# A change to a kernel

A Trainium2 kernel in raw Bass. Each change is traced through the code before it is run; then its result is given, and at the end why.

## The inputs

From the reference program:

~~~python
D_MODEL = 1024
BATCH = 1
SEQ = 512
DEPTH = 1
DEC_BATCH = 1
DEC_SEQ = 32
PAST_LEN = 1024
CHUNK = 64
D_MIX = D_MODEL
D_MLSTM = D_MIX // 2
D_RET = D_MIX - D_MLSTM
H_M = 4
H_R = 4
DH_M = D_MLSTM // H_M
DH_R = D_RET // H_R
D_FF = ((8 * D_MODEL // 3 + 255) // 256) * 256
D_IN = 4 * D_MLSTM + 4 * D_RET + 2 * H_M
ROPE_BASE = 10000.0
EPS = 1e-6
GN_EPS = 1e-5
LOG_GAMMA = np.log(1.0 - 2.0 ** (-5.0 - np.arange(H_R))).astype(np.float32)
kernel_name = "hymba_mlstm_retention_macaron_stream_step"
_drawn_inputs = setup_inputs
def setup_inputs(seed: int = 0) -> dict:
    key = jax.random.key(seed)
    ks = jax.random.split(key, 24)
    nrm = jax.random.normal
    gain = lambda k, d: 1.0 + 0.02 * nrm(k, (DEPTH, d), jnp.float32)
    b_gates = jnp.concatenate([
        0.1 * nrm(ks[10], (DEPTH, H_M), jnp.float32),
        jnp.linspace(3.0, 6.0, H_M, dtype=jnp.float32)[None, :] + 0.1 * nrm(ks[11], (DEPTH, H_M), jnp.float32)], axis=-1)
    return {
        "x_prompt": nrm(ks[0], (BATCH, SEQ, D_MODEL), jnp.float32),
        "x_sample": nrm(ks[1], (DEC_BATCH, DEC_SEQ, D_MODEL), jnp.float32),
        "state_mlstm_C": 0.1 * nrm(ks[2], (DEPTH, DEC_BATCH, H_M, DH_M, DH_M), jnp.float32),
        "state_mlstm_n": 0.1 * nrm(ks[3], (DEPTH, DEC_BATCH, H_M, DH_M), jnp.float32),
        "state_mlstm_m": 0.5 * nrm(ks[4], (DEPTH, DEC_BATCH, H_M), jnp.float32),
        "state_ret_R": 0.1 * nrm(ks[5], (DEPTH, DEC_BATCH, H_R, DH_R, DH_R), jnp.float32),
        "g_ffn1": gain(ks[6], D_MODEL),
        "w_ffn1_gate": nrm(ks[7], (DEPTH, D_MODEL, D_FF), jnp.float32) * D_MODEL ** -0.5,
        "w_ffn1_up": nrm(ks[8], (DEPTH, D_MODEL, D_FF), jnp.float32) * D_MODEL ** -0.5,
        "w_ffn1_down": nrm(ks[9], (DEPTH, D_FF, D_MODEL), jnp.float32) * D_FF ** -0.5,
        "g_mix": gain(ks[12], D_MODEL),
        "w_in": nrm(ks[13], (DEPTH, D_MODEL, D_IN), jnp.float32) * D_MODEL ** -0.5,
        "b_gates": b_gates,
        "g_gn_mlstm": gain(ks[14], D_MLSTM),
        "g_gn_ret": gain(ks[15], D_RET),
        "w_out": nrm(ks[16], (DEPTH, D_MIX, D_MODEL), jnp.float32) * D_MIX ** -0.5,
        "g_ffn2": gain(ks[17], D_MODEL),
        "w_ffn2_gate": nrm(ks[18], (DEPTH, D_MODEL, D_FF), jnp.float32) * D_MODEL ** -0.5,
        "w_ffn2_up": nrm(ks[19], (DEPTH, D_MODEL, D_FF), jnp.float32) * D_MODEL ** -0.5,
        "w_ffn2_down": nrm(ks[20], (DEPTH, D_FF, D_MODEL), jnp.float32) * D_FF ** -0.5,
        "g_final": 1.0 + 0.02 * nrm(ks[21], (D_MODEL,), jnp.float32),
    }
def setup_inputs(seed=0):
    import zlib
    import numpy as np
    out = dict(_drawn_inputs(seed))
    spreads = {}
    factors = {'g_ffn1': 3.336, 'g_gn_mlstm': 8.0, 'g_gn_ret': 7.545, 'g_ffn2': 8.0, 'g_final': 2.743}
    for name, (base, spread) in spreads.items():
        noise = np.random.default_rng([zlib.crc32(name.encode()), seed]).standard_normal(out[name].shape)
        drawn = base * np.exp(spread * noise) if base else spread * noise
        out[name] = __import__('jax').numpy.asarray(drawn.astype(out[name].dtype))
    for name, factor in factors.items():
        out[name] = (out[name] * factor).astype(out[name].dtype)
    return out
~~~

## The kernel

This version passes the check below. Parts that the changes do not touch are left out, as marked.

~~~python
from contextlib import ExitStack
import numpy as np
import concourse.bass as bass
from concourse import mybir
ALU = mybir.AluOpType
ACT = mybir.ActivationFunctionType
F32 = mybir.dt.float32
F32R = mybir.dt.float32r
P = 128
H = 4
EPS = 1e-6
GN_EPS = 1e-5
PAST_LEN = 1024
ROPE_BASE = 10000.0
LOG_GAMMA = np.log(1.0 - 2.0 ** (-5.0 - np.arange(H))).astype(np.float32)
def shape_tables(tp, ts):
# ... lines 17 to 25 left out
    scale = np.float32(P ** -0.5)
    decay = [np.where(diff >= 0, np.exp(lg * np.maximum(diff, 0)), 0).astype(np.float32) * scale for lg in LOG_GAMMA]
    cross = [np.broadcast_to(np.exp(lg * (idx + 1)), (P, P)) for lg in LOG_GAMMA]
    tail = np.stack([np.exp(lg * (P - 1 - idx)) * scale for lg in LOG_GAMMA], 1)
    tail_s = np.stack([np.exp(lg * np.maximum(ts - 1 - idx, 0)) * scale for lg in LOG_GAMMA], 1)
    cols = [np.concatenate([cos, cos]), np.concatenate([sin, -sin]), *decay, *cross, tail, tail_s]
    table = np.ascontiguousarray(np.concatenate(cols, axis=1).astype(np.float32))
    assert table.shape == (P, 2 * t + 8 * P + 8)
    return table
def hybrid_trunk_step(nc, x_prompt, x_sample, state_mlstm_C, state_mlstm_n, state_mlstm_m, state_ret_R,
# ... lines 36 to 39 left out
    TP, D = x_prompt.shape[1], x_prompt.shape[2]
    TS = x_sample.shape[1]
    T = TP + TS
# ... lines 43 to 46 left out
    NC = TP // P
    CH = [slice(c * P, (c + 1) * P) for c in range(NC)] + [slice(TP, T)]
    V1 = P + 1
    assert D == 8 * P and T % 2 == 0 and TH <= 512 and TP == 512 and TS == 32
# ... lines 51 to 98 left out
    STEPS = NP + 2 * DOWNS
# ... lines 100 to 108 left out
        return next(c for c in range(3) if p in PAIRS[c])
# ... lines 110 to 115 left out
    STEP_DOWN = PAIRS[0].stop - 1
# ... lines 117 to 143 left out
    with ExitStack() as ctx:
        at = {"next": -(-nc.sbuf_base // 32) * 32}
        def sb(name, shape, dt=F32):
            handle = nc.alloc_sbuf_tensor_at(name, shape, dt, offset=at["next"])
            at["next"] += -(-int(np.prod(shape[1:])) * 4 // 32) * 32
            return handle
# ... lines 150 to 158 left out
        sq_sum, ident = sum_ident[:, 0:T], sum_ident[:, T:T + P]
# ... lines 160 to 208 left out
        at["next"] = h_region + (STD // 2) * 2 * BLOCKS * TH * 4
        x_hat = sb("x_hat", [P, DT, T])
        x_sum = sb("x_sum", [P, 2, KH, TH])
        gate_s = sb("gate_s", [P, T])
        gate_r = sb("gate_r", [P, T])
        assert at["next"] <= h_op_end
        at["next"] = h_region
        h_raw = sb("h_raw", [P, GROUPS, 2, BLOCKS, TH])
        at["next"] = h_region
        h_hi = sb("h_hi", [P, FIRST_TILES, T], F32R)
        h_lo_region = at["next"]
        h_lo = sb("h_lo", [P, FIRST_TILES, T], F32R)
        assert at["next"] <= h_region + (STD // 2) * 2 * BLOCKS * TH * 4
        at["next"] = h_lo_region
        h_plain = sb("h_plain", [P, FIRST_TILES, T])
        at["next"] = stage_region
        y_hi_m = sb("y_hi_m", [P, H, T], F32R)
        y_lo_m = sb("y_lo_m", [P, H, T], F32R)
        y_ret_region = at["next"]
        y_hi_r = sb("y_hi_r", [P, H, T], F32R)
        y_lo_r = sb("y_lo_r", [P, H, T], F32R)
        y_ret_end = at["next"]
        at["next"] = y_ret_region
        rows = sb("rows", [H, 5, T])
        row_cols = sb("row_cols", [64, T])
# ... lines 234 to 240 stand in the diff
        state_in = sb("state_in", [P, 2 * H, V1])
        state_p = sb("state_p", [P, 2 * H, V1])
        state_s = sb("state_s", [P, 2 * H, V1])
        chain = sb("chain", [P, NC - 1, V1])
        mlstm_only = at["next"]
        weights_arg = sb("weights_arg", [P, T])
        weights = sb("weights", [P, T])
        gate_copy = weights[0:32 + H, :]
        at["next"] = mlstm_only
        rot = sb("rot", [P, 2, T])
        past = sb("past", [P, T])
        q_past = sq_sum
        score_tail = sb("score_tail", [P, T + (NC + 1) * P])
        scores = score_tail[:, 0:T]
        k_tail = score_tail[:, T:T + (NC + 1) * P].rearrange("p (c d) -> p c d", d=P)
        v_tok = sb("v_tok", [P, NC + 1, V1])
        o_tok = sb("o_tok", [P, NC + 1, P])
        gate_act_region = at["next"]
        gate_act = sb("gate_act", [P, T])
        y_f = sb("y_f", [P, T])
        after_y_f = at["next"]
        at["next"] = gate_act_region
        bm_split = sb("bm_split", [H, 2, T], F32R)
# ... lines 264 to 275 stand in the diff
        assert at["next"] <= nc.sbuf_usable_end, (at["next"], nc.sbuf_usable_end, ffn_end, mixer_end)
        I_ROW, F_ROW, E_ROW, LF_ROW, M_ROW = range(5)
        B_ROW, BM_ROW = F_ROW, E_ROW
        M_PREV, M_OUT = 4, 9
        ACT_CHUNKS = (NC - 1, NC)
        COS, SIN, DECAY, CROSS = 0, T, 2 * T, 2 * T + H * P
        TAIL, TAIL_S = CROSS + H * P, CROSS + H * P + H
        row_copy = nc.dram_tensor("row_copy", (H, T), F32, kind="Internal").ap()
        dense = [ctx.enter_context(nc.psum_tensor(f"dense{n}", [P, 2, 512], F32)) for n in range(2)]
        X = ctx.enter_context(nc.psum_tensor("core_banks", [P, 4, 512], F32))
        def bank_of(t):
            for first in T_STD:
                if 0 <= t - first < 2 * STD:
                    return (dense[0], dense[1], X[:, 2:4, :])[(t - first) % 3]
            return dense[(t - (t > T_OUT + 2)) % 2]
        def mixed(c, cols=slice(0, P)):
            b, o = (2, c) if c < 3 else (3, c - 3)
            return X[0:P if c < NC else TS, b, o * V1 + cols.start:o * V1 + cols.stop]
        def out_tile(j):
            return X[:, 2:4, :] if j == 2 else bank_of(T_OUT + j)
        def turned_sample(j):
            d = j // 2
            return (dense[d % 2][0:TS, 1, 0:P] if j % 2 else X[0:TS, d % 2, 0:P])
        def last_turn(c, j):
            m = j - (DT - 2)
            if c == NC:
                return X[0:TS, 1 - m, (2 + m) * P:(3 + m) * P]
            a = 2 * (c % 2) + m
            bank = X[:, 2, :] if c < 2 else X[:, 3, :] if m else dense[1][:, 1, :]
            return bank[:, a * P:(a + 1) * P]
        def end_square(j):
            return sq_sum if j == 0 else rstd[:, :] if j in (DT - 4, DT - 1) else sq[:, :]
        def final_sum(c):
            return dense[0][0:P if c < NC else TS, 0 if c < 2 else 1, c:c + 1]
# ... lines 310 to 315 stand in the diff
            return flat[:, a:a + P]
        def y_hi(kt):
            return (y_hi_m if kt < H else y_hi_r)[:, kt % H, :]
        def y_lo(kt):
            return (y_lo_m if kt < H else y_lo_r)[:, kt % H, :]
        def block_of(buf, n, o):
            q = (2 * (U_DOWN[n] % 4) + o) % 8
            return buf[:, q // 2, KH * (q % 2):KH * (q % 2) + KH, :]
        def source_area(e, a, slots):
            part = w_raw[:, RAW_OF[a // 2], KH * (a % 2):KH * (a % 2 + slots), :] if e else w_src[:, a:a + slots, :, :]
            return part.rearrange("p k m -> p (k m)") if e else part.rearrange("p s k m -> p (s k m)")
        def both_sides(e, o):
            return source_area(e, 2 * SIDES[o][0], 2).rearrange("p (k w) -> p k w", w=2 * P)
        def source(e, o):
            if o in SIDES:
                m = SIDES[o][1]
                return both_sides(e, o)[:, :, m * P:(m + 1) * P]
            return source_area(e, ALONE[o], 1).rearrange("p (k m) -> p k m", m=P)
        def unit_raw(s):
            return in_first[:, :, :] if s == U_IN else w_raw[:, s % RAW, 0:k_tiles(s), :]
        def pair_banks(e):
            return dense[e][:, 0, 0:TH], dense[e][:, 1, 0:TH], X[:, e, 0:TH]
        def x_op(early, late, o):
            return early[:, o, :, :] if o < 3 else late[:, o - 3, :, :]
        def x_source(o):
# ... lines 341 to 400 left out
        table_loaded = sem("table_loaded")
        mixer_consts = sem("mixer_consts")
# ... lines 403 to 426 left out
        mixed_done = sem("mixed_done")
# ... lines 428 to 469 left out
        def chained(eng, s):
            count = [0]
            def link(ins):
                count[0] += 1
                ins.then_inc(s, 1)
                eng.wait_ge(s, count[0])
            return link
# ... lines 477 to 485 left out
        def _(sp):
            def load_x(c):
                if c == NC - 1:
                    sp.dma_start(x_tok[:, c, 0:D // 2], x_prompt[0, CH[c], 0:D // 2]).then_inc(x_loaded[c], 16)
                    sp.dma_start(x_tok[:, c, D // 2:D], x_prompt[0, CH[c], D // 2:D]).then_inc(x_end_loaded, 16)
                elif c < NC:
                    sp.dma_start(x_tok[:, c, :], x_prompt[0, CH[c], :]).then_inc(x_loaded[c], 16)
# ... lines 493 to 518 left out
            def load_blocks(n, g, quarter):
                e, first, second = g % 2, STEPS * n, STEPS * n + STEP_DOWN + 1
                blocks = ((1, both_sides(e, 1), quarter(0, 0, 2)), (4, source(e, 4), quarter(0, 1)),
                          (5, both_sides(e, 5), quarter(1, 0, 2)))
                for o, out, view in blocks:
                    if g == first:
                        sp.wait_ge(unit_done, U_STD[n] + 1)
                    elif g == first + 1:
# ... lines 527 to 563 left out
            for h in range(2 * H):
# ... lines 565 to 567 left out
                if h == 0:
                    sp.wait_ge(product_done, BLOCKS * STEPS)
                    sp.dma_start(table[:, :], tables[:, :]).then_inc(table_loaded, 16)
# ... lines 571 to 590 left out
            for c in (0, 1, 2, 3, NC):
                sp.wait_ge(y_done[c], Y_PARTS[c])
                if c < NC:
                    sp.dma_start(y_prompt[0, CH[c], :], y_tok[:, c, :]).then_inc(stored, 16)
# ... lines 595 to 598 left out
        def _(pe):
# ... lines 600 to 631 left out
            def norm_sums_of(n):
# ... lines 633 to 636 left out
                else:
                    pe.wait_ge(x_rstd_ready, 1)
                    out = whole(X[:, 0:2, :])
                    for c in range(NC + 1):
                        n_c = P if c < NC else TS
                        last = nc.tensor.transpose(out[:, CH[c]], x_rstd[0:n_c, c:c + 1].broadcast_to([n_c, P]), ident[0:n_c, 0:n_c])
# ... lines 643 to 827 left out
            def turn_out(j):
# ... lines 829 to 831 left out
                for c in range(NC):
                    nc.tensor.transpose(X[:, 2 + j % 2, CH[c]], x_gain[:, j % 2, CH[c]], ident[:, :])
                nc.tensor.transpose(turned_sample(j), x_gain[:, j % 2, TP:T], ident[:, :]).then_inc(out_turned, 1)
            def turn_last(step):
                pe.wait_ge(x_gained, DT - 2 + step + 2)
                pe.wait_ge(out_taken, DT - 2)
                for j in ((DT - 2, DT - 1), (DT - 1,), (DT - 2,))[step]:
                    for c in END_CHUNKS[min(step, 1)]:
                        last = nc.tensor.transpose(last_turn(c, j), x_gain[:, j % 2, CH[c]], ident[:, :])
                last.then_inc(out_turned, 1)
            def sum_last(step):
                pe.wait_ge(last_summed, step + 1)
                for c in END_CHUNKS[step]:
                    last = nc.tensor.matmul(final_sum(c), sq_last[:, 0, CH[c]], ones[:, 0:1], start=True, stop=True)
                last.then_inc(final_sums, 1)
            def turn_dummies(n):
                for _ in range(n):
                    nc.tensor.transpose(X[:, 1, 0:P], ident[:, :], ident[:, :])
# ... lines 850 to 853 left out
            for c, half in X_PIECES:
                if (c, half) == (2, 0):
                    pe.wait_ge(gains_loaded, 16 * 6)
                    nc.tensor.transpose(X[:, 3, 0:5 * DT], gain_rows[:, :], ident[0:5 * DT, 0:5 * DT]).then_inc(gains_moved, 1)
                pe.wait_ge(x_end_loaded if (c, half) == (NC - 1, 1) else x_loaded[c], 16)
                if c == NC:
                    for j in range(SAMPLE_TURNS):
                        last = nc.tensor.transpose(X[:, 2, j * P:(j + 1) * P], x_tok[:, c, j * P:(j + 1) * P], ident[:, :])
                else:
                    if c >= 2:
                        pe.wait_ge(x_taken, X_BY_DVE.index((c - 2, half)) + 1)
                    for k in range(DT // 2):
                        j = half * DT // 2 + k
                        last = nc.tensor.transpose(dense[c % 2][:, half, k * P:(k + 1) * P], x_tok[:, c, j * P:(j + 1) * P],
                                                   ident[:, :])
                last.then_inc(x_moved, 1)
            pe.wait_ge(picks_ready, 1)
            pe.wait_ge(x_summed, X_ORDER.index(NC) + 1)
            nc.tensor.matmul(X[0:TS, 0, 0:1], sample_pick[:, :], x_sums[:, NC:NC + 1], start=True, stop=True)\
                .then_inc(sample_summed, 1)
            turn_dummies(KEEP_WARM)
            ffn(0, 0)
            def p(h, what, cols):
                return projected(h, what)[:, cols]
            def step_scores(h):
                if h >= H:
                    pe.wait_ge(rotated, 2 * (h - H) + 2)
                pe.wait_ge(evicted, T_IN + 4 * h + 3)
                if h:
                    pe.wait_ge(normed, h)
                    pe.wait_ge(normed_act, h)
                else:
# ... lines 886 to 899 stand in the diff
                pe.wait_ge(scores_weighted, h + 1)
                pe.wait_ge(v_ready, h + 1)
                for c in range(NC + 1):
                    b, o = (0, c) if c < 3 else (1, c - 3)
                    last = nc.tensor.matmul(X[:, b, o * V1:(o + 1) * V1], k_tail[:, c, :], v_tok[:, c, :],
                                            start=True, stop=True)
                last.then_inc(updates_done, 1)
            def step_mix(h):
                pe.wait_ge(states_ready, h + 1)
                pe.wait_ge(q_past_ready, h + 1)
                if h == 0:
                    pe.wait_ge(state_loaded, 16 * (2 + H))
                for c in range(NC + 1):
                    b, o = (2, c) if c < 3 else (3, c - 3)
                    out = X[:, b, o * V1:(o + 1) * V1]
                    block = slice(c * P, (c + 1) * P)
                    last = nc.tensor.matmul(out, score_tail[:, block], v_tok[:, c, :], start=True, stop=c == 0)
                    if c:
                        state = chain[:, c - 1, :] if c < NC else state_in[:, h, :]
                        last = nc.tensor.matmul(out, sum_ident[:, block], state, start=False, stop=True)
                last.then_inc(mixed_done, 1)
            def step_turn(h):
                pe.wait_ge(normed, h + 1)
                pe.wait_ge(normed_act, h + 1)
                flat = X[:, 0:2, :].rearrange("p a b -> p (a b)")
                for c in range(NC):
                    nc.tensor.transpose(flat[:, CH[c]], o_tok[:, c, :], ident[:, :])
                nc.tensor.transpose(flat[:, TP:TP + P], o_tok[:, NC, :], ident[:, :]).then_inc(turned, 1)
            def first_rows():
                pe.wait_ge(gate_cols_ready, 1)
                pe.wait_ge(bm_split_ready, 1)
                for out, cols in ((X[:, 2, :], slice(0, TP)), (X[:, 3, 0:TS], slice(TP, T))):
# ... lines 932 to 934 left out
            def gate_columns():
                pe.wait_ge(gate_rows_ready, 1)
                for c in range(NC):
                    nc.tensor.transpose(X[:, 2, c * 64:(c + 1) * 64], row_cols[:, CH[c]], ident[0:64, 0:64])
                nc.tensor.transpose(X[0:TS, 2, NC * 64:(NC + 1) * 64], row_cols[:, TP:T], ident[0:64, 0:64])
# ... lines 940 to 1000 left out
        def _(act):
            link = chained(act, act_step)
            def split_hi(i, s, step):
                if s >= U_END:
                    return
                if s == U_GATE:
                    act.wait_ge(gates_loaded, 16 * 4)
                    act.wait_ge(gate_slots_zeroed, 1)
                    for n in range(2):
                        last = nc.scalar.activation(w_hi[:, s % 4, :, 32 * n:32 * n + H], w_gates[:, :, H * n:H * (n + 1)], ACT.Copy)
# ... lines 1011 to 1025 left out
                nc.scalar.activation(w_hi[:, s % 4, 0:k_tiles(s), :], raw, ACT.Copy).then_inc(w_hi_ready, 1)
# ... lines 1027 to 1030 left out
            def normed_hi(i, j, t, g, step):
# ... lines 1032 to 1034 left out
                nc.scalar.activation(xg_hi[:, j + step * i, :], xT[:, j + step * i, :], ACT.Copy,
                                     scale=gains[:, bass.ds(g + j + step * i, 1)]).then_inc(xg_hi_ready, 1)
            def root(n):
                act.wait_ge(norm_sums, n + 1)
                if n == 0:
                    nc.scalar.activation(rstd[:, :], whole(X[:, 0:2, :]), ACT.Copy).then_inc(rstd_ready, 1)
                    return
                nc.scalar.activation(rstd[:, :].rearrange("p (a b) -> p a b", a=2), X[:, 0:2, 0:TH], ACT.Sqrt, scale=1.0 / D,
# ... lines 1043 to 1056 left out
            def block_to_hi(n, g, o):
# ... lines 1058 to 1070 left out
                nc.scalar.activation(block_of(w_hi, n, o), source(e, o), ACT.Copy).then_inc(block_hi, 1)
# ... lines 1072 to 1076 left out
            def x_to_hi(n, o):
# ... lines 1078 to 1080 left out
                nc.scalar.activation(x_op(x_op_hi, x_late_hi, o), x_source(o), ACT.Copy, scale=-1.0 if o == 6 else 1.0)\
                    .then_inc(x_op_hi_ready, 1)
            def copy_product(n, p, o):
# ... lines 1084 to 1092 left out
                nc.scalar.activation(out, pair_banks(e)[BANK[o]], ACT.Copy).then_inc(product_copied, 1)
            def h_to_hi(n, k, o):
# ... lines 1095 to 1098 left out
                nc.scalar.activation(h_op[:, k % GROUPS, 0, o, :], h_source(k, o), ACT.Copy, scale=-1.0 if o == 6 else 1.0)\
                    .then_inc(h_op_hi_ready, 1)
            def first_to_hi(n, slot):
# ... lines 1102 to 1105 left out
                nc.scalar.activation(h_hi[:, slot, :], h_plain[:, slot, :], ACT.Copy).then_inc(first_h_hi, 1)
# ... lines 1107 to 1112 left out
            def silu_last(n, p, Q):
                act.wait_ge(product_done, BLOCKS * step_of_pair(n, p) + BLOCKS)
                nc.scalar.activation(pair_gate[0][:, TH:T], pair_banks(0)[0], ACT.Silu, scale=-1.0).then_inc(pair_gate_silu, 1)
# ... lines 1116 to 1191 left out
            def times_gain(j):
# ... lines 1193 to 1195 left out
                nc.scalar.activation(x_gain[:, j % 2, :], xT[:, j, :], ACT.Copy,
                                     scale=gains[:, G_FINAL + j:G_FINAL + j + 1]).then_inc(x_gained, 1)
# ... lines 1198 to 1227 left out
            def last_times_gain(j, half, o):
                act.wait_ge(down_taken, BLOCKS * down_index(1, 2, DOWNS - 1) + LAST_ORDER.index(o) + 1)
                act.wait_ge(out_turned, j - 1)
                nc.scalar.activation(x_gain[:, j % 2, HALF_COLS[half]], xT[:, j, HALF_COLS[half]], ACT.Copy,
                                     scale=gains[:, G_FINAL + j:G_FINAL + j + 1]).then_inc(x_gained, 1)
            def last_root(step):
                act.wait_ge(final_sums, step + 1)
                if step:
                    nc.scalar.activation(rms_tok[0:TS, 0, NC:NC + 1], final_sum(NC), ACT.Sqrt, scale=1.0 / D, bias=eps[0:TS, :])
                bank, a = dense[0][:, step, :], 2 * step
                nc.scalar.activation(rms_tok[:, 0, a:a + 2], bank[:, a:a + 2], ACT.Sqrt, scale=1.0 / D, bias=eps[:, :])\
                    .then_inc(final_root, 1)
            def scale_chunk(c, cols):
                act.wait_ge(final_rstd, 1 if c < 2 else 2)
                act.wait_ge(out_taken, DT - 1 if c < 2 else DT + 1)
                nc.scalar.activation(y_tok[:, c, cols], y_tok[:, c, cols], ACT.Copy, scale=rms_tok[:, 1, c:c + 1])\
# ... lines 1244 to 1262 left out
            link(nc.scalar.activation(unused[:, :], eps[:, :], ACT.Square))
# ... lines 1264 to 1275 left out
            nc.scalar.activation(gains[:, :], X[:, 3, 0:5 * DT], ACT.Copy).then_inc(gains_ready, 1)
# ... lines 1277 to 1279 left out
            nc.scalar.activation(xT[:, a:a + DT // 2, CH[c]], dense[c % 2][:, half, :].rearrange("p (k d) -> p k d", d=P), ACT.Copy)\
                .then_inc(x_taken_act, 1)
            def quarter_to_hi(u, q):
                k = slice(q * DT // 4, (q + 1) * DT // 4)
                act.wait_ge(quarter_loaded[u][q], 16)
                nc.scalar.activation(w_hi[:, u, k, :], w_raw[:, u, k, :], ACT.Copy).then_inc(quarter_hi[u], 1)
            quarter_to_hi(0, 0)
            for j in range(DT):
                act.wait_ge(x_taken, len(X_BY_DVE) - (j < DT // 2))
                if j == DT // 2:
                    act.wait_ge(x_taken_act, 1)
                normed_hi(0, j, None, G_FFN1, 0)
                if j == 0:
                    quarter_to_hi(1, 0)
                if j == 1:
                    quarter_to_hi(0, 1)
                    quarter_to_hi(1, 1)
                if j == 3:
                    for u in range(2):
                        act.wait_ge(w_loaded[u], 16)
                        nc.scalar.activation(w_hi[:, u, DT // 2:DT, :], w_raw[:, u, DT // 2:DT, :], ACT.Copy).then_inc(w_hi_ready, 1)
            for n, c in enumerate(X_ORDER[-2:]):
                square_x(len(X_ORDER) - 2 + n, c)
            ffn(0, 0)
            def step_values(h):
                act.wait_ge(scores_done, h + 1)
                if h:
# ... lines 1307 to 1318 stand in the diff
                if h:
                    act.wait_ge(y_ready, h)
                nc.scalar.activation(gate_act[:, :], projected(h, 3), ACT.Sigmoid if h < H else ACT.Silu)\
                    .then_inc(gate_act_ready, 1)
            def step_o(h):
                act.wait_ge(shift_ready, h + 1)
                if h:
                    act.wait_ge(turned, h)
                for c in ACT_CHUNKS:
                    n = P if c < NC else TS
                    last = nc.scalar.activation(o_tok[0:n, c, :], mixed(c), ACT.Identity,
                                                scale=small[0:n, 4, c:c + 1], bias=small[0:n, 5, c:c + 1])
                last.then_inc(normed_act, 1)
            def step_y(h):
                act.wait_ge(y_ready, h + 1)
                nc.scalar.activation(y_hi(h), y_f[:, :], ACT.Copy).then_inc(y_hi_ready, 1)
            def step_weights(h):
                act.wait_ge(arg_ready, h + 1)
                if h:
                    act.wait_ge(scores_weighted, h)
                for c in range(NC + 1):
                    n = P if c < NC else TS
                    last = nc.scalar.activation(weights[0:n, CH[c]], weights_arg[0:n, CH[c]], ACT.Exp,
                                                bias=key_col[0:n, c, h:h + 1])
                last.then_inc(weights_ready, 1)
# ... lines 1344 to 1346 left out
                for c in range(NC + 1):
                    if h:
                        source = row_all[:, h % 2, CH[c]]
                    else:
                        source = X[:, 2, CH[c]] if c < NC else X[:, 3, 0:TS]
                    last = nc.scalar.activation(past[:, CH[c]], source, ACT.Exp, bias=m_prev_all[:, h, c:c + 1])
# ... lines 1353 to 1356 left out
            link(nc.scalar.activation(unused[:, :], eps[:, :], ACT.Exp))
            act.wait_ge(gates_biased, 1)
            link(nc.scalar.activation(rows[:, E_ROW, :], rows[:, F_ROW, :], ACT.Abs))
            link(nc.scalar.activation(rows[:, LF_ROW, :], rows[:, E_ROW, :], ACT.Exp, scale=-1.0))
            nc.scalar.activation(rows[:, E_ROW, :], rows[:, LF_ROW, :], ACT.Ln, bias=ones[0:H, 0:1]).then_inc(gates_ln, 1)
            link(nc.scalar.activation(unused[:, :], eps[:, :], ACT.Exp))
            for h in range(2 * H):
                for u in range(4):
                    if h or u in (1, 3):
                        split_hi(0, U_IN + 4 * h + u + 2, 0)
                    if h == 0 and u == 1:
                        act.wait_ge(mixer_consts, 1)
                        nc.scalar.activation(sel_r[:, :, :], sel[:, :, :], ACT.Copy)
# ... lines 1370 to 1373 left out
                    if h == 0 and u == 2:
                        act.wait_ge(gate_rows_ready, 1)
                        nc.scalar.activation(bm_split[:, 0, :], rows[:, BM_ROW, :], ACT.Copy).then_inc(bm_hi_ready, 1)
                        act.wait_ge(gate_cols_moved, 1)
                        cols = X[:, 2, 0:(NC + 1) * 64].rearrange("p (c q) -> p c q", q=64)
                        nc.scalar.activation(key_col[:, 0:NC, :], cols[:, 0:NC, 0:H], ACT.Copy)
                        nc.scalar.activation(key_col[0:TS, NC, :], cols[0:TS, NC, 0:H], ACT.Copy)
                        nc.scalar.activation(neg_m_exp[:, 0:NC, :], cols[:, 0:NC, 32:32 + H], ACT.Exp)
                        nc.scalar.activation(neg_m_exp[0:TS, NC, :], cols[0:TS, NC, 32:32 + H], ACT.Exp)
                        nc.scalar.activation(m_prev_all[:, :, :], X[:, 3, 0:H * (NC + 1)].rearrange("p (h c) -> p h c", h=H),
                                             ACT.Copy).then_inc(gate_cols_ready, 1)
# ... lines 1385 to 1404 left out
        def _(dve):
            link = chained(dve, dve_step)
# ... lines 1407 to 1812 left out
            for c, half in X_BY_DVE:
                dve.wait_ge(x_moved, X_PIECES.index((c, half)) + 1)
                if c < NC:
                    tiles = dense[c % 2][:, half, :].rearrange("p (k d) -> p k d", d=P)
                    a = half * DT // 2
                    nc.vector.tensor_copy(xT[:, a:a + DT // 2, CH[c]], tiles).then_inc(x_taken, 1)
                else:
                    tiles = X[:, 2, 0:SAMPLE_COLS].rearrange("p (j t q) -> p j q t", t=TS, q=SAMPLE_PARTS)
                    nc.vector.tensor_copy(xT[:, :, CH[c]].rearrange("p (q j) t -> p j q t", j=SAMPLE_TURNS), tiles)\
# ... lines 1822 to 1846 left out
            def take(t, out, scale=None):
                if scale is None:
                    return nc.vector.tensor_tensor(split_cols(out), halves(bank_of(t)), split_cols(rstd[:, :]), ALU.mult)
                return nc.vector.scalar_tensor_tensor(split_cols(out), halves(bank_of(t)), scale, split_cols(rstd[:, :]),
                                                      ALU.mult, ALU.mult)
            def take_rotated(t, n):
# ... lines 1853 to 1857 left out
                nc.vector.tensor_tensor(split_cols(rot[:, 0, :]), tile, split_cols(table[:, COS:COS + T]), ALU.mult)
                for a, b in ((0, 64), (64, 0)):
                    last = nc.vector.tensor_tensor(split_cols(rot[a:a + 64, 1, :]), tile[b:b + 64],
                                                   split_cols(table[b:b + 64, SIN:SIN + T]), ALU.mult)
# ... lines 1862 to 1868 left out
            def gate_rows_start():
                dve.wait_ge(evicted, T_GATE + 1)
                dve.wait_ge(gates_loaded, 16 * 4)
                for a, row in ((1, F_ROW), (0, I_ROW)):
                    part = slice(32 * a, 32 * a + H)
                    link(nc.vector.tensor_tensor(rows[:, row, :], gate_copy[part], rstd[part, :], ALU.mult))
# ... lines 1875 to 1877 left out
                nc.vector.tensor_copy(row_small[:, M_PREV + NC:M_PREV + NC + 1], row_small[:, 2:3])
            def gate_rows_end():
                dve.wait_ge(gates_ln, 1)
                r = lambda n, cols=slice(0, T): rows[:, n, cols]
                link(nc.vector.scalar_tensor_tensor(r(LF_ROW), r(F_ROW), 0.0, r(E_ROW), ALU.min, ALU.subtract))
                nc.vector.tensor_tensor_scan(r(M_ROW, slice(0, TP)), r(LF_ROW, slice(0, TP)), r(I_ROW, slice(0, TP)), 0.0,
                                             ALU.add, ALU.max)
                nc.vector.tensor_tensor_scan(r(M_ROW, CH[NC]), r(LF_ROW, CH[NC]), r(I_ROW, CH[NC]), row_small[:, 2:3],
                                             ALU.add, ALU.max)
                for c in range(NC + 1):
                    n = P if c < NC else TS
                    last = nc.vector.tensor_tensor_scan(r(B_ROW, CH[c]), ones[0:H, 0:n], r(LF_ROW, CH[c]), 0.0, ALU.mult, ALU.add)
                link(last)
                dve.wait_ge(mixer_consts, 1)
                nc.vector.tensor_tensor(r(BM_ROW), r(B_ROW), r(M_ROW), ALU.subtract)
                nc.vector.tensor_tensor(row_cols[0:H, :], r(I_ROW), r(B_ROW), ALU.subtract)
                nc.vector.tensor_scalar(row_cols[32:32 + H, :], r(M_ROW), -1.0, None, ALU.mult)
                nc.vector.tensor_copy(row_small[:, M_PREV + 1:M_PREV + NC], rows[:, M_ROW, P - 1:TP - 1:P])\
                    .then_inc(gate_rows_ready, 1)
                nc.vector.tensor_copy(row_small[:, M_OUT:M_OUT + 1], rows[:, M_ROW, TP - 1:TP])
                nc.vector.tensor_copy(row_small[:, M_OUT + 1:M_OUT + 2], rows[:, M_ROW, T - 1:T])
            def step_scores(h):
                dve.wait_ge(scores_done, h + 1)
                if h:
                    dve.wait_ge(mixed_done, h)
# ... lines 1903 to 1918 stand in the diff
            def step_states(h):
                dve.wait_ge(updates_done, h + 1)
                if h == 0:
                    dve.wait_ge(state_loaded, 16 * (2 + H))
                add = lambda c: X[:, 0 if c < 3 else 1, (c % 3) * V1:(c % 3 + 1) * V1]
                def kept(c, n):
                    if h < H:
                        return past[:, CH[c].stop - 1:CH[c].stop]
                    return float(np.exp(LOG_GAMMA[h - H] * np.float32(n)))
                sample_in = state_in[:, h, :]
                nc.vector.scalar_tensor_tensor(state_s[:, h, :], sample_in, kept(NC, TS), X[:, 1, V1:2 * V1], ALU.mult, ALU.add)
                link(nc.vector.tensor_copy(chain[:, 0, :], add(0)))
                for c in range(1, NC):
                    out = chain[:, c, :] if c < NC - 1 else state_p[:, h, :]
                    last = nc.vector.scalar_tensor_tensor(out, chain[:, c - 1, :], kept(c, P), add(c), ALU.mult, ALU.add)
                    if c < NC - 1:
                        link(last)
                last.then_inc(states_ready, 1)
            def step_norm(h):
                dve.wait_ge(mixed_done, h + 1)
                den, inv, var, root, scale, shift = (small[:, k, :] for k in range(6))
                if h < H:
                    parts = []
                    for a, b, n in ((0, 3, P), (3, 4, P), (4, 5, TS)):
                        total = X[0:n, 2 + a // 3, (a % 3) * V1:(a % 3 + b - a) * V1].rearrange("p (c d) -> p c d", d=V1)[:, :, P]
                        parts.append((den[0:n, a:b], total, neg_m_exp[0:n, a:b, h]))
                    for out, total, floor in parts:
                        nc.vector.scalar_tensor_tensor(out, total, -1.0, floor, ALU.mult, ALU.max)
                for c in range(NC + 1):
                    last = nc.vector.bn_stats(stats[0:P if c < NC else TS, c, :], mixed(c))
                link(last)
# ... lines 1950 to 1952 left out
                for c in range(NC + 1):
                    n = P if c < NC else TS
                    last = nc.vector.bn_aggr(mean_var[0:n, c, :], stats[0:n, c, :])
                link(last)
                if h < H:
                    link(nc.vector.reciprocal(inv, den))
                    link(nc.vector.tensor_tensor(var, mean_var[:, :, 1], inv, ALU.mult))
                    link(nc.vector.tensor_tensor(var, var, inv, ALU.mult))
                    nc.vector.tensor_scalar(var, var, GN_EPS, None, ALU.add).then_inc(var_ready, 1)
                    dve.wait_ge(root_ready, h + 1)
                    link(nc.vector.tensor_tensor(scale, root, inv, ALU.mult))
                else:
                    nc.vector.tensor_scalar(var, mean_var[:, :, 1], GN_EPS, None, ALU.add).then_inc(var_ready, 1)
                    dve.wait_ge(root_ready, h + 1)
                    link(nc.vector.tensor_copy(scale, root))
                nc.vector.scalar_tensor_tensor(shift, mean_var[:, :, 0], -1.0, scale, ALU.mult, ALU.mult).then_inc(shift_ready, 1)
                dve.wait_ge(shift_ready, h + 1)
                for c in range(ACT_CHUNKS[0]):
                    last = nc.vector.tensor_scalar(o_tok[:, c, :], mixed(c), scale[:, c:c + 1], shift[:, c:c + 1],
# ... lines 1972 to 1981 left out
            def step_arg(h):
# ... lines 1983 to 1987 left out
                grid = lambda ap: ap.rearrange("p (c d) -> p c d", c=NC)
                m = mask[:, :].rearrange("p (c d) -> p c d", c=1).broadcast_to([P, NC, P])
                row, row_end = (row_all[:, h % 2, 0:TP], row_all[0:TS, h % 2, TP:T]) if h else (X[:, 2, :], X[0:TS, 3, 0:TS])
                nc.vector.tensor_tensor(grid(weights_arg[:, 0:TP]), grid(row), m, ALU.add)
                nc.vector.tensor_tensor(weights_arg[0:TS, TP:T], row_end, mask[0:TS, 0:TS], ALU.add).then_inc(arg_ready, 1)
# ... lines 1993 to 2043 left out
        def _(pool):
            link = chained(pool, pool_step)
            def triangle(ap, pattern, op, fill, base=0, mult=1):
                return nc.gpsimd.affine_select(out=ap, in_=ap, compare_op=op, fill=fill, base=base, pattern=pattern,
                                               channel_multiplier=mult)
            nc.gpsimd.memset(ones[:, :], 1.0).then_inc(ones_ready, 1)
            link(nc.gpsimd.memset(ident[:, :], 0.0))
            link(nc.gpsimd.memset(x_rstd[:, :], 1.0))
            triangle(ident[:, :], [[-1, P]], ALU.not_equal, 1.0).then_inc(consts_ready, 1)
            nc.gpsimd.memset(eps[:, :], EPS).then_inc(consts_ready, 1)
            link(nc.gpsimd.memset(sample_pick[:, :], 1.0))
            link(triangle(sample_pick[:, :], [[-SAMPLE_PARTS, TS]], ALU.is_ge, 0.0))
            triangle(sample_pick[:, :], [[SAMPLE_PARTS, TS]], ALU.is_ge, 0.0, base=SAMPLE_PARTS - 1, mult=-1).then_inc(picks_ready, 1)
            def add_square(j):
                if j == 0:
                    pool.wait_ge(norm_sums, 2)
                    link(nc.gpsimd.memset(sq_sum[:, :], 0.0))
# ... lines 2061 to 2067 left out
                    pool.wait_ge(end_landed, 16 * ((DT - 5) * n + j - 1))
                nc.gpsimd.dma_start(sq_sum[:, :], sq[:, :], accum_op=ALU.add).then_inc(end_landed, 16)
            def add_blocks(g, quarter):
                e = g % 2
                pool.wait_ge(block_loaded[e][1], 16 * (g // 2 + 1))
                nc.gpsimd.dma_start(source(e, 1), quarter(0, 0), accum_op=ALU.add).then_inc(block_summed[e][1], 16)
                pool.wait_ge(block_loaded[e][4], 16 * (g // 2 + 1))
                nc.gpsimd.dma_start(source(e, 4), quarter(1, 1), accum_op=ALU.add).then_inc(block_summed[e][4], 16)
            def ffn(n, w_gate, w_up, w_down):
                for c in range(3):
                    for p in PAIRS[c]:
                        add_blocks(step_of_pair(n, p), pair_quarter((w_gate, w_up)[p % 2], p))
                    if c:
                        for d in range(DOWNS):
                            add_blocks(step_of_down(n, c, d), down_quarter(w_down, c, d))
                for j in range(1, DT - 4):
                    add_end_square(n, j)
                if n == 0:
                    pool.wait_ge(product_done, BLOCKS * STEP_LAST + 2)
                    nc.gpsimd.memset(w_hi[:, U_GATE % 4, :, :].bitcast(F32), 0.0).then_inc(gate_slots_zeroed, 1)
            link(nc.gpsimd.memset(minus_half[:, :], -0.5))
            pool.wait_ge(x_mean_ready, 2)
            nc.gpsimd.tensor_tensor(x_rstd[:, :], x_rstd[:, :], minus_half[:, :], ALU.pow).then_inc(x_rstd_ready, 1)
            ffn(0, w_ffn1_gate, w_ffn1_up, w_ffn1_down)
            pool.wait_ge(product_done, BLOCKS * STEPS)
# ... lines 2093 to 2098 stand in the diff
            nc.gpsimd.memset(scores[:, TP:T], 0.0)
            nc.gpsimd.memset(k_tail[:, NC, :], 0.0)
            nc.gpsimd.memset(v_tok[:, NC, 0:P], 0.0)
            nc.gpsimd.memset(o_tok[:, NC, :], 0.0)
            nc.gpsimd.memset(neg_m_exp[:, :, :], 1.0)
            nc.gpsimd.memset(v_tok[:, :, P:V1], 1.0)
            nc.gpsimd.memset(small[:, 0, :], 1.0)
            nc.gpsimd.memset(mean_var[:, :, :], 0.0)
            nc.gpsimd.memset(small[:, 6, :], -0.5)
            nc.gpsimd.memset(state_in[:, H:2 * H, P:V1], 0.0).then_inc(mixer_consts, 1)
            def step_q_past(h):
                if h < H:
                    pool.wait_ge(past_ready, h + 1)
                    pool.wait_ge(evicted, T_IN + 4 * h + 1)
                else:
                    pool.wait_ge(rotated, 2 * (h - H) + 1)
                if h:
                    pool.wait_ge(mixed_done, h)
                if h < H:
                    nc.gpsimd.tensor_tensor(q_past[:, :], projected(h, 0), past[:, :], ALU.mult).then_inc(q_past_ready, 1)
                    return
                grid = lambda ap: ap.rearrange("p (c d) -> p c d", c=NC)
                d = CROSS + (h - H) * P
                cross = table[:, d:d + P].rearrange("p (c d) -> p c d", c=1).broadcast_to([P, NC, P])
                nc.gpsimd.tensor_tensor(grid(q_past[:, 0:TP]), grid(projected(h, 0)[:, 0:TP]), cross, ALU.mult)
                nc.gpsimd.tensor_tensor(q_past[:, TP:T], projected(h, 0)[:, TP:T], table[:, d:d + TS], ALU.mult)\
                    .then_inc(q_past_ready, 1)
            def step_root(h):
                pool.wait_ge(var_ready, h + 1)
                nc.gpsimd.tensor_tensor(small[:, 3, :], small[:, 2, :], small[:, 6, :], ALU.pow).then_inc(root_ready, 1)
# ... lines 2129 to 2131 left out
            def spread_row(h):
# ... lines 2133 to 2135 left out
                nc.gpsimd.dma_start(row_all[:, h % 2, :], row_copy[h:h + 1, :].broadcast_to([P, T])).then_inc(row_landed[h % 2], 16)
# ... lines 2137 to 2141 left out
            for h in range(2 * H):
                for u in range(4):
# ... lines 2144 to 2148 left out
                    if h == 1 and u == 3:
                        pool.wait_ge(table_loaded, 16)
                        pool.wait_ge(rstd_ready, 2)
                        nc.gpsimd.tensor_tensor(table[:, COS:COS + T], table[:, COS:COS + T], rstd[:, :], ALU.mult)
                        nc.gpsimd.tensor_tensor(table[:, SIN:SIN + T], table[:, SIN:SIN + T], rstd[:, :], ALU.mult)\
# ... lines 2154 to 2187 left out
~~~

## The check

Each version is built for the chip and then run in the instruction-level simulator with its race detector on. The run must end, and the outputs must be finite and agree with the reference within bounds. A version can fail by a data race, a semaphore race, a deadlock, NaN or inf, wrong values, a read of memory that it has not written, or a refusal by the build. The simulator fills memory that was never written with NaN and refuses most reads of bytes that still belong to an earlier tile.

## Change 1, to the kernel above

~~~diff
--- before.py
+++ after.py
@@ -234,7 +234,11 @@
         sel = sb("sel", [H, H, P])
         assert at["next"] <= y_ret_end
         at["next"] = y_ret_end
-        proj = sb("proj", [P, 2, 4, T])
+        proj_region = at["next"]
+        proj_wide = sb("proj_wide", [P, 2 * (2 * 4 * T + P) - 3 * T])
+        proj = proj_wide[:, 0:2 * 4 * T].rearrange("p (n a t) -> p n a t", n=2, a=4)
+        ident_near = proj_wide[:, 2 * 4 * T:2 * 4 * T + P]
+        at["next"] = proj_region + (2 * 4 * T + P) * 4
         table = sb("table", [P, tables.shape[1]])
         sel_r = sb("sel_r", [H, H, P], F32R)
         row_all = sb("row_all", [P, 2, T])
@@ -264,12 +268,17 @@
         assert at["next"] <= after_y_f
         at["next"] = after_y_f
         mask = sb("mask", [P, P])
-        key_col = sb("key_col", [P, NC + 1, H])
-        neg_m_exp = sb("neg_m_exp", [P, NC + 1, H])
-        m_prev_all = sb("m_prev_all", [P, H, NC + 1])
-        stats = sb("stats", [P, NC + 1, 6])
-        mean_var = sb("mean_var", [P, NC + 1, 2])
-        small = sb("small", [P, 7, NC + 1])
+        tables_of = {}
+        minis = sb("minis", [P, (NC + 1) * (3 * H + 15)])
+        first = 0
+        for name, inner in (("key_col", H), ("neg_m_exp", H), ("stats", 6), ("mean_var", 2)):
+            tables_of[name] = minis[:, first:first + (NC + 1) * inner].rearrange("p (c a) -> p c a", a=inner)
+            first += (NC + 1) * inner
+        for name, outer in (("m_prev_all", H), ("small", 7)):
+            tables_of[name] = minis[:, first:first + (NC + 1) * outer].rearrange("p (a c) -> p a c", a=outer)
+            first += (NC + 1) * outer
+        key_col, neg_m_exp, m_prev_all = (tables_of[name] for name in ("key_col", "neg_m_exp", "m_prev_all"))
+        stats, mean_var, small = (tables_of[name] for name in ("stats", "mean_var", "small"))
         mixer_end = at["next"]
         at["next"] = max(ffn_end, mixer_end)
         assert U_IN % RAW == 1 and 1 not in RAW_READ
@@ -310,6 +319,12 @@
         SLOT = (3, 1, 2, 0)
         def projected(h, what):
             return proj[:, h % 2, SLOT[what], :]
+        def query_and_ident(h, c):
+            q = (h % 2) * 4 * T + SLOT[0] * T + c * P
+            stride = 2 * 4 * T - q
+            return proj_wide[:, q:q + 2 * stride].rearrange("p (a s) -> p a s", a=2)[:, :, 0:P]
+        KEY_CHUNKS = X[:, 0:2, :].rearrange("p a b -> p (a b)").rearrange("p (c a d) -> p c a d", c=NC, a=2)
+        SCORES_OF, KEYS_OF = KEY_CHUNKS[:, :, 0, :], KEY_CHUNKS[:, :, 1, :]
         def sample_block(h, what):
             flat = proj[:, h % 2, :, :].rearrange("p a t -> p (a t)")
             a = SLOT[what] * T + TP
@@ -886,14 +901,14 @@
                     pe.wait_ge(past_ready, 1)
                 if h:
                     pe.wait_ge(y_ready, h)
+                if h == 0:
+                    pe.wait_ge(mixer_consts, 1)
                 for c in range(NC):
-                    nc.tensor.transpose(X[:, 0, CH[c]], p(h, 1, CH[c]), ident[:, :])
+                    nc.tensor.matmul(KEY_CHUNKS[:, c, :, :], p(h, 1, CH[c]), query_and_ident(h, c), start=True, stop=True)
                 for c in range(NC):
-                    nc.tensor.transpose(X[:, 1, CH[c]], p(h, 2, CH[c]), ident[:, :])
+                    nc.tensor.transpose(X[:, 3, CH[c]], p(h, 2, CH[c]), ident[:, :])
                 nc.tensor.transpose(X[:, 2, 0:P], sample_block(h, 1), ident[:, :])
                 nc.tensor.transpose(X[:, 2, P:2 * P], sample_block(h, 2), ident[:, :])
-                for c in range(NC):
-                    nc.tensor.matmul(X[:, 3, CH[c]], p(h, 1, CH[c]), p(h, 0, CH[c]), start=True, stop=True)
                 nc.tensor.matmul(X[:, 2, 2 * P:2 * P + TS], sample_block(h, 1), p(h, 0, CH[NC]),
                                  start=True, stop=True).then_inc(scores_done, 1)
             def step_updates(h):
@@ -1307,12 +1322,7 @@
                     act.wait_ge(mixed_done, h)
                 if h == 0:
                     act.wait_ge(mixer_consts, 1)
-                if h == H:
-                    act.wait_ge(table_loaded, 16)
-                if h >= H:
-                    nc.scalar.activation(k_tail[:, 0:NC, :], X[:, 0, :].rearrange("p (c d) -> p c d", c=NC), ACT.Copy,
-                                         scale=table[:, TAIL + h - H:TAIL + h - H + 1])
-                nc.scalar.activation(v_tok[:, 0:NC, 0:P], X[:, 1, :].rearrange("p (c d) -> p c d", c=NC), ACT.Copy)\
+                nc.scalar.activation(v_tok[:, 0:NC, 0:P], X[:, 3, :].rearrange("p (c d) -> p c d", c=NC), ACT.Copy)\
                     .then_inc(v_ready, 1)
             def step_gate(h):
                 act.wait_ge(evicted, T_IN + 4 * h + 4)
@@ -1903,16 +1913,17 @@
                 grid = lambda ap: ap.rearrange("p (c d) -> p c d", c=NC)
                 if h < H:
                     dve.wait_ge(weights_ready, h + 1)
-                    nc.vector.tensor_tensor(scores[:, 0:TP], X[:, 3, :], weights[:, 0:TP], ALU.mult)
+                    nc.vector.tensor_tensor(grid(scores[:, 0:TP]), SCORES_OF, grid(weights[:, 0:TP]), ALU.mult)
                     nc.vector.tensor_tensor(scores[0:TS, TP:T], X[0:TS, 2, 2 * P:2 * P + TS], weights[0:TS, TP:T], ALU.mult)
                     keep = grid(weights[:, 0:TP])[:, :, P - 1:P].broadcast_to([P, NC, P])
-                    nc.vector.tensor_tensor(k_tail[:, 0:NC, :], grid(X[:, 0, :]), keep, ALU.mult)
+                    nc.vector.tensor_tensor(k_tail[:, 0:NC, :], KEYS_OF, keep, ALU.mult)
                     nc.vector.tensor_scalar(k_tail[0:TS, NC, :], X[0:TS, 2, 0:P], weights[0:TS, T - 1:T], None, ALU.mult)
                 else:
                     d = DECAY + (h - H) * P
                     decay = table[:, d:d + P].rearrange("p (c d) -> p c d", c=1)
-                    nc.vector.tensor_tensor(grid(scores[:, 0:TP]), grid(X[:, 3, :]), decay.broadcast_to([P, NC, P]), ALU.mult)
+                    nc.vector.tensor_tensor(grid(scores[:, 0:TP]), SCORES_OF, decay.broadcast_to([P, NC, P]), ALU.mult)
                     nc.vector.tensor_tensor(scores[0:TS, TP:T], X[0:TS, 2, 2 * P:2 * P + TS], table[0:TS, d:d + TS], ALU.mult)
+                    nc.vector.tensor_scalar(k_tail[:, 0:NC, :], KEYS_OF, table[:, TAIL + h - H:TAIL + h - H + 1], None, ALU.mult)
                     nc.vector.tensor_scalar(k_tail[0:TS, NC, :], X[0:TS, 2, 0:P],
                                             table[0:TS, TAIL_S + h - H:TAIL_S + h - H + 1], None, ALU.mult)
                 nc.vector.tensor_copy(v_tok[0:TS, NC, 0:P], X[0:TS, 2, P:2 * P]).then_inc(scores_weighted, 1)
@@ -2093,6 +2104,8 @@
             pool.wait_ge(w_lo_ready, U_IN + 1)
             link(nc.gpsimd.memset(mask[:, :], 0.0))
             link(triangle(mask[:, :], [[1, P]], ALU.is_ge, -1e30, mult=-1))
+            link(nc.gpsimd.memset(ident_near[:, :], 0.0))
+            link(triangle(ident_near[:, :], [[-1, P]], ALU.not_equal, 1.0))
             link(nc.gpsimd.memset(sel[:, :, :], 1.0))
             link(triangle(sel[:, :, :], [[-1, H], [0, P]], ALU.is_equal, 0.0))
             nc.gpsimd.memset(row_cols[:, :], 0.0)
~~~

### Trace

1. The hunks in order.
 - Hunk 1: `proj` becomes a view of `proj_wide`, declared [P, 2*(2*4*T+P) - 3*T], with `ident_near` behind it; `at["next"]` is set back to the end of `ident_near`.
 - Hunk 2: six small tensors become views of one `minis`.
 - Hunk 3: adds `query_and_ident`, `KEY_CHUNKS`, `SCORES_OF`, `KEYS_OF`.
 - Hunk 4 (PE `step_scores`): one matmul per chunk gives scores and the transposed key in banks 0 and 1; values go to bank 3; adds a wait on `mixer_consts`.
 - Hunk 5 (ACT `step_values`): drops the `k_tail` scaling and the `table_loaded` wait, reads bank 3.
 - Hunk 6 (DVE `step_scores`): reads the strided views and takes over the retention `k_tail`.
 - Hunk 7 (Pool): builds `ident_near` before `mixer_consts`.

2. Hunk 1, sizes. T = 544, so 2*4*T = 4352, plus P gives 4480. Declared width is 8960 - 1632 = 7328 elements, 29312 bytes. Only 4480 elements (17920 bytes) are reserved; the tail of 11392 bytes overlaps `table` and what follows. Is any tail element accessed? `table` has 2*544+1024+8 = 2120 columns (8480 bytes), `sel_r` 4*128*4 = 2048 bytes, `row_all` 4352, so the overlap stays among the mixer tensors. `alloc_sbuf_tensor_at` takes explicit offsets, and the passing code overlaps tensors on purpose (`h_raw`, `h_hi`, `h_plain`), so aliasing is accepted. Whether the wide tensor exceeds usable SBUF: later mixer tensors after it total table 8480 + sel_r 2048 + row_all 4352 + states 3*8*129*4 = 12384, already above 11392. It ends inside the mixer.

3. Hunk 1, reach of the strided operand. For h%2=0, SLOT[0]=3: q = 1632 + 128c; stride = 4352 - q. At c=0 stride = 2720; end q+2*stride = 8704 - q = 7072, within 7328. At c=3 q = 2016, end 6688. For h%2=1, q = 2176+1632+128c = 3808..4192; c=3 has stride 160, end 4512. At c=0 stride 544, end 4896. The maximum end is 7072. The expected maximum matches 8704 - 1632 = 7072 and the declared 8960 - 1632 = 7328 exceeds it by 256. All slices are legal. After `[:, :, 0:P]` the second block starts at q+stride = 4352, exactly `ident_near`. Every stride is at least P, so blocks do not overlap.

4. Is this operand legal? It is [P, 2, 128] with steps (stride, 1), one partition per row. The largest stride 2720 fits 16 bits. The later dim stays in the same row, since q+stride+128 = 4480 < 7328. The moving count is 256, at most 512. F32 operands on both sides, as in the old score matmul, so dtype does not change. The rearrange `"p (a s) -> p a s"` on 2*stride columns divides exactly.

5. Could the race detector see the unused span as read? The pattern enumerates only the two 128-column blocks, not the gap. If a tracker used bounding extents, for h=0 it would cover proj slots 3 through 4480, including the h%2=1 slots being evicted by other engines. The access pattern itself names only the two blocks; the view's full extent of 7072 is trimmed by `0:P`. An exact-address detector sees no conflict, and the printed lines do not show an extents-based one. The residue is a tool risk only.

6. Hunk 2. Width: (NC+1)*(3H+15) = 5*27 = 135. Used: key_col 20, neg_m_exp 20, stats 30, mean_var 10, m_prev_all 20, small 35: total 135. Bytes: 540, rounded to 544. Formerly: 80→96, 96, 120→128, 40→64, 96, 140→160 = 640. It saves 96 bytes, while `ident_near` adds 512: net growth 416 bytes. Does it fit? The assert compares `max(ffn_end, mixer_end)` with the usable end, and many sizes are left out; the total cannot be formed. Growth is small and the packing suggests a tight budget, but nothing printed shows an overflow.

7. The views: `key_col[:, 0:NC, :]` keeps (c,a); `m_prev_all[:, h, c:c+1]` and `small[:, 4, :]` keep (a,c). `small[:, k, :]` in `step_norm` gives `den[0:n, a:b]`, still 2-D. `key_col[0:n, c, h:h+1]` is [n,1]. `neg_m_exp[0:n, a:b, h]` is strided by 4. Packing leaves all offsets 4-byte aligned. Writers under these names: Pool memsets for `neg_m_exp`, `small`, `mean_var`; ACT for `key_col`, `m_prev_all`. They write their own disjoint regions.

8. Hunk 3 PSUM views. `X[:, 0:2, :]` flattens to 1024 = 4 chunks * 2 * 128. Chunk c occupies 256c..256c+255: c=0,1 in bank 0, c=2,3 in bank 1. No matmul output crosses a bank. `X` is a context tensor entered before these lines, and T, NC are defined. `KEY_CHUNKS[:, c, :, :]` is [P,2,128], matching the moving shape.

9. Hunk 4 arithmetic. out = lhsT.T @ rhs with lhsT = key [d, k], giving out[k, q] = scores with a=0 and out[k, d] = key transposed with a=1. `SCORES_OF` takes a=0 and `KEYS_OF` a=1: consistent. Old scores used the same orientation. Is the identity exact? A full F32 matmul times 1.0 plus zeros keeps the key to fp32 accuracy. The other summands are 0 * key, finite only if every partition of the key is finite; a finite projection suffices.

10. `first_mm` clears: chunk 1 in bank 0 has start=True and clears bits for chunk 0, but data stay and no later matmul accumulates into chunk 0. Bank 2 keeps its transposes and one matmul, each start.

11. Bank 3's liveness. Previously bank 3 was scores, written by PE in the same `step_scores` under the same waits, and read by DVE. Now ACT reads it for `v_tok`. Who reads bank 3 earlier? `mixed(3)`, `mixed(4)` of head h-1 by DVE `bn_stats` and ACT `step_o`, and for the mLSTM heads their column P by DVE in `step_norm`; PE waits `normed` and `normed_act` at h. Both cover it as before. For h=0, `step_arg` and `step_weights` read X[:, 3, 0:TS] and X[:, 2, :]; the `else` branch waits `past_ready`, and ACT's wait on `arg_ready` in `step_weights` covers DVE's read. The old code likewise wrote bank 3, but last, after the bank 0/1 transposes; bank 2 was also written under the same waits. No wait stood between these writes, so the order required was already enforced at the top.

12. Banks 0 and 1 before, for h >= 1: previous readers are DVE `step_states` (chain, state_p, state_s) and the y step over the turned tile. PE waits `y_ready` h, after `turned`, after `normed` h; DVE in order ran `step_states(h-1)` before `step_norm(h-1)`. Covered.

13. Next writers after this step. `step_updates(h)` writes banks 0 and 1. Readers of 0/1 are now only DVE, released by `scores_weighted` on the last DVE copy; the wait `scores_weighted, h+1` is there. Formerly ACT read 0 and 1 too and `v_ready` covered it. Does DVE's last-instruction increment cover earlier DVE ones? The queue is strict FIFO and was trusted for the same reads before. `step_mix(h)` writes banks 2 and 3: ACT's read of bank 3 ends with `v_ready`, which PE waited for in `step_updates`. Closed.

14. Same-time bank collisions: ACT reads bank 3 while DVE reads banks 0, 1, 2. Formerly ACT 0,1 and DVE 3,0,2: in the old retention heads ACT bank 0 and DVE bank 0 were ordered elsewhere or only for DVE k_tail; now no bank is shared. PE writes no bank of X during that time: its next writes there come after both waits.

15. Hunk 5: `k_tail` for h ≥ H moves to DVE. WAR: `k_tail` is `score_tail`, read by PE `step_updates(h-1)`; DVE waits `mixed_done, h`, later in PE order. DVE's `table` read: `decay` and `TAIL_S` already read `table` in the DVE branch, so its `table_loaded` must already be seen; further, the DVE `take_rotated` reads tables scaled by Pool, after Pool waited `table_loaded`. `TAIL + h - H` is one column [P,1] fp32. ACT's removed wait served only the removed read in printed code. The scale value equals the old one. `tensor_scalar` with one PSUM input, pointer scalar in SBUF, output SBUF [P,4,128]: legal. The `tensor_tensor` calls have only one PSUM input each.

16. `v_ready` still increments once per head on the value copy. PE's wait for `k_tail` from ACT through `v_ready` is replaced by `scores_weighted`. Counts are unchanged.

17. Hunk 7: does `ident_near` collide with the FFN's bytes? It lies in the region after `y_ret_end`, alongside `proj`, and Pool starts these memsets after `product_done, BLOCKS*STEPS` and `w_lo_ready, U_IN+1`. The latter suggests FFN buffers aliased. `table` just behind is loaded after only `product_done`, and `proj` in front is written at eviction of later projections. `ident_near` lies where `table` used to begin, and the shift moves later tensors by 512 bytes. The FFN buffers `h_raw` and `x_sum` are placed from `h_region`, which is set in left-out lines; the printed lines alone do not show whether they reach it.

18. Pool ordering: memset then `link`, which waits its own completion; triangle on `[[-1, P]]` with not_equal fill 1.0 copies the `ident` construction exactly. The triangle is linked, so completed before `mixer_consts` increments. PE waits `mixer_consts, 1` before its first use; one increment, so the threshold holds. Deadlock? Pool's chain needs `w_lo_ready, U_IN+1` and `product_done`, both before PE's scores; ACT and DVE already wait `mixer_consts` earlier in gate work (`gate_rows_end`). No cycle. `pool_step` count grows inside `chained`, counted automatically.

19. PE on later heads needs no fresh wait, since its own wait at h=0 precedes. Is `ident_near` ever overwritten? `ffn(1)` buffers may, but after all heads; `table`'s wide alias is never written through `proj_wide`. `proj` writes stay below column 4352.

20. Every traced place closes. The riskiest new access is the moving operand of `query_and_ident`, closed by `stride = 2 * 4 * T - q` landing on column 4352 and by `pe.wait_ge(mixer_consts, 1)`. Residual risks are the 512-byte shift against unseen layout lines and treatment of the overlapping `proj_wide`. The forecast is a pass.

Verdict before the run: it passes the check (chance of passing: 80 in 100).

### Result

The version passed the check. It also gave the right result on a Trainium2 chip.

## Why change 1 passed

A near version failed with a data race:

~~~text
PsumBankConflict: PSUM bank conflict (core 0): DVE READ(core_banks) and the earlier Activation READ(core_banks) both use PSUM bank 4, partitions 0-31, and nothing orders them: the earlier instruction is Activation instruction #493 and engine DVE is only synchronized with Activation instructions through #492.
Prior Instruction I-10879 : ACT Activation wait:S[table_loaded]>=16 out=[dt.float32@score_tail_108_set+544:[[1184, 128], [1, 512]]] in=[dt.float32@core_banks_set+128:[[2048, 128], [256, 4], [1, 128]], 0, dt.float32@table_97_set+2112:[[2120, 128], [1, 1]], 0] func=ActivationFunctionType.Copy 
[cut]
~~~

From that version to this one:

~~~diff
--- before.py
+++ after.py
@@ -1323,9 +1323,4 @@
                 if h == 0:
                     act.wait_ge(mixer_consts, 1)
-                if h == H:
-                    act.wait_ge(table_loaded, 16)
-                if h >= H:
-                    nc.scalar.activation(k_tail[:, 0:NC, :], KEYS_OF, ACT.Copy,
-                                         scale=table[:, TAIL + h - H:TAIL + h - H + 1])
                 nc.scalar.activation(v_tok[:, 0:NC, 0:P], X[:, 3, :].rearrange("p (c d) -> p c d", c=NC), ACT.Copy)\
                     .then_inc(v_ready, 1)
@@ -1929,4 +1924,5 @@
                     nc.vector.tensor_tensor(grid(scores[:, 0:TP]), SCORES_OF, decay.broadcast_to([P, NC, P]), ALU.mult)
                     nc.vector.tensor_tensor(scores[0:TS, TP:T], X[0:TS, 2, 2 * P:2 * P + TS], table[0:TS, d:d + TS], ALU.mult)
+                    nc.vector.tensor_scalar(k_tail[:, 0:NC, :], KEYS_OF, table[:, TAIL + h - H:TAIL + h - H + 1], None, ALU.mult)
                     nc.vector.tensor_scalar(k_tail[0:TS, NC, :], X[0:TS, 2, 0:P],
                                             table[0:TS, TAIL_S + h - H:TAIL_S + h - H + 1], None, ALU.mult)
~~~

The place where this could most easily break is the PSUM bank split between ACT and DVE. After the change `KEY_CHUNKS` puts chunks 0 and 1 in X's bank 0 and chunks 2 and 3 in bank 1, scores and turned keys side by side. DVE must read both banks for `SCORES_OF`, so any ACT read of `KEYS_OF` meets DVE in a bank.

The near version kept that ACT read: `nc.scalar.activation(k_tail[:, 0:NC, :], KEYS_OF, ACT.Copy, ...)`. The message names it: input at core_banks+128 with steps 256 by 4, output score_tail+544, against a DVE READ of the same PSUM bank 4 that nothing orders. Two reads collide too: the PSUM page says ScalarE-read with VectorE-read on one bank and quadrant raises `PSUM_COLLISION`, so message and page agree.

This version moves the scaling to `nc.vector.tensor_scalar(k_tail[:, 0:NC, :], KEYS_OF, ...)`. In `step_scores`/`step_values` ACT then reads only bank 3 of X and DVE only banks 0, 1 and 2. In the kernel before the change, keys alone filled bank 0 and scores bank 3; for h >= H ACT read banks 0 and 1, DVE banks 3 and 2. PE's wait on `scores_weighted` at the head of `step_updates` covers the moved read.

The trace in hindsight. Step 14 decided it, with step 13 for the reuse of the banks. Step 14's "Formerly ACT 0,1 and DVE 3,0,2" merges two cases: for h < H ACT read only bank 1 and DVE 3, 2, 0; for h >= H ACT read 0 and 1 and DVE 3 and 2. Its "in the old retention heads ACT bank 0 and DVE bank 0 were ordered elsewhere" is false: DVE did not read bank 0 there. Step 3's "c=3 has stride 160, end 4512" is right, as is its maximum of 7072. Step 11's "but last" is false: in the old code the sample score matmul into bank 2 came after the writes to bank 3; nothing rested on it. Step 7's list of writers is incomplete: ACT also writes `neg_m_exp`, and DVE writes `stats`, `mean_var` and `small`. Steps 6 and 17 rested on left-out layout lines, and step 11 on the left-out increment of `past_ready`; the DVE has no `table_loaded` wait of its own, and what orders its reads of `table` is step 15's chain through Pool. The pass settles the space, and in the simulator the overlapping `proj_wide` and the extents doubt of step 5.

To carry over. When a change packs two results into one PSUM bank, list which engine reads each result: ScalarE and VectorE reads of one bank and quadrant need an order between them, even where both only read disjoint columns.
